# A change to a kernel

A Trainium2 kernel in Tile. Each change is traced through the code before it is run; then its result is given, and at the end why.

## The inputs

From the reference program:

~~~python
D_MODEL = 1024
BATCH = 1
SEQ = 256
DEPTH = 1
CHUNK = 64
EPS = 1e-6
RWKV_HEAD = 64
RWKV_HEADS = 8
RWKV_WIDTH = RWKV_HEADS * RWKV_HEAD
DECAY_LORA = 64
ICLR_LORA = 64
GATE_LORA = 128
GN_EPS = 64e-5
MLSTM_HEADS = 4
MLSTM_DK = 64
MLSTM_DV = 128
MLSTM_QK = MLSTM_HEADS * MLSTM_DK
MLSTM_WIDTH = MLSTM_HEADS * MLSTM_DV
CONV_WIDTH = 4
GATE_SOFTCAP = 15.0
MIX_WIDTH = RWKV_WIDTH + MLSTM_WIDTH
RWKV_COLS = 3 * RWKV_WIDTH + DECAY_LORA + ICLR_LORA + GATE_LORA
MLSTM_COLS = 2 * MLSTM_QK + 2 * MLSTM_WIDTH + 2 * MLSTM_HEADS
IN_COLS = RWKV_COLS + MLSTM_COLS
N_GROUPS = 4
EXPERTS_PER_GROUP = 8
N_EXPERTS = N_GROUPS * EXPERTS_PER_GROUP
TOP_K = 2
D_EXPERT = 256
DEPTH_2 = 2
N_EVEN = (DEPTH_2 + 1) // 2
N_ODD = DEPTH_2 // 2
GLA_HEADS = 4
GLA_DK = 64
GLA_DV = 128
GLA_RANK = 16
GLA_TAU = 16.0
GLA_CHUNK = 64
GLA_QK = GLA_HEADS * GLA_DK
GLA_V = GLA_HEADS * GLA_DV
SWA_HEADS = 8
SWA_KV_HEADS = 2
SWA_HEAD_DIM = 64
SWA_GROUP = SWA_HEADS // SWA_KV_HEADS
WINDOW = 128
def setup_inputs(seed=0):
    out = dict(first_inputs(seed))
    for name, value in second_inputs(seed + 1).items():
        if name != "x":
            out[name + "_2"] = value
    return out
def setup_inputs(seed=0):
    import zlib
    import numpy as np
    out = dict(_drawn_inputs(seed))
    spreads = {}
    factors = {'ada_b': 4.535,
     'mix_norm_w': 8.0,
     'rwkv_w_up': 25.304,
     'rwkv_k_k': 200.0,
     'rwkv_k_a': 4.478,
     'rwkv_gn_w': 64.0,
     'rwkv_gn_b': 200.0,
     'mlstm_conv_b': 200.0,
     'mlstm_i_b': 64.0,
     'mlstm_hn_w': 64.0,
     'ffn_norm_w': 34.528,
     'moe_b_group': 64.0,
     'moe_b_router': 64.0,
     'final_norm_w': 2.718,
     'gla_b_gate_2': 8.0,
     'gla_norm_w_2': 23.933,
     'attn_sinks_2': 200.0,
     'rwkv_w0': 8.0,
     'mlstm_conv_w': 8.0,
     'mlstm_f_b': 8.0,
     'ada_b_2': 2.956,
     'rel_bias_2': 20.594,
     'pool_scale_2': 5.947}
    for name, (base, spread) in spreads.items():
        noise = np.random.default_rng([zlib.crc32(name.encode()), seed]).standard_normal(out[name].shape)
        drawn = base * np.exp(spread * noise) if base else spread * noise
        out[name] = __import__('jax').numpy.asarray(drawn.astype(out[name].dtype))
    for name, factor in factors.items():
        out[name] = (out[name] * factor).astype(out[name].dtype)
    return out
~~~

## The kernel

This version passes the check below. Parts that the changes do not touch are left out, as marked.

~~~python
from contextlib import ExitStack
import numpy as np
import concourse.bass as bass
import concourse.tile as tile
from concourse import mybir
from concourse._compat import with_exitstack
F32 = mybir.dt.float32
F32R = mybir.dt.float32r
BF16 = mybir.dt.bfloat16
U32 = mybir.dt.uint32
I32 = mybir.dt.int32
AF = mybir.ActivationFunctionType
ALU = mybir.AluOpType
AX = mybir.AxisListType
PSUM = bass.MemoryType.PSUM
T = 256
D = 1024
EPS = 1e-6
GN_EPS = 64e-5
DECAY = float(np.exp(-0.5))
NEG = -1e30
LEVELS = (16, 32)
NWSLOT = 8
NSPLIT = 3
LOAD = 2.91
NT4 = 28
CAP = 32
MOE_AHEAD = 12
ENDS = 3
FB, KO = 1, 1
FA, F1, KA = 1, 0, 1
G1 = 1
PA, PB, PF = (0, 1, 2), (), (6, 6)
BIG1, BIG2 = (), (0,)
XO = 1
W8 = 2
W9 = 0
XS = 1
LD = 1
W7 = 2
E4N, E5N, E6, EP, AH = 2, 0, 2, 1, 3
# ... lines 42 to 48 stand in the diff
R5 = 0
R6 = 0
E5 = 3
GM = -1
VC = 2
WA = 9
EX = 1
CAT = (0, 1)
REUSE = 28
W1 = 4
W2 = 2
W3 = 0
W4 = 0
HB = 0
LB = 0
E3 = 0
E4 = 0
W5 = 0
W6 = 0
N1 = 99
E1, E2 = 9, 4
BAND = 143
VEC_ROWS = [
    ("rwkv_mu", 14), ("rwkv_w0", 4), ("rwkv_a0", 4), ("rwkv_k_k", 4),
    ("rwkv_k_a", 4), ("rwkv_r_k", 4), ("rwkv_gn_w", 4), ("rwkv_gn_b", 4), ("mlstm_conv_w", 16),
    ("mlstm_conv_b", 4), ("mlstm_hn_w", 4),
    ("norm_w_2", 32), ("gla_b_gate_2", 2), ("gla_norm_w_2", 1), ("pool_scale_2", 8),
    ("final_norm_w", 8), ("final_norm_w_2", 8),
]
VEC_OFF = {}
_o = 0
for _n, _r in VEC_ROWS:
    VEC_OFF[_n] = _o
    _o += _r
assert _o <= 128
def shape_constants():
    parts = []
    off = {}
    def put(name, a):
        a = np.asarray(a, np.float32)
        full = np.zeros((128, a.shape[1]), np.float32)
        full[: a.shape[0]] = a
        off[name] = (sum(p.shape[1] for p in parts), a.shape[1])
        parts.append(full)
    i = np.arange(128)
    j64 = np.arange(64)
    put("ident", np.eye(128))
    same = (i[:, None] // 64 == i[None, :] // 64).astype(np.float32)
    put("hsel", (i[:, None] // 64 == np.arange(2)[None, :]).astype(np.float32))
    put("late", np.zeros((128, 0)))
    rst = np.ones((128, T), np.float32)
    rst[:, ::64] = 0.0
    put("reset64", rst)
    put("negmask", np.where(i[:, None] <= np.arange(T)[None, :], 0.0, NEG))
    put("triu", (i[:, None] <= i[None, :]).astype(np.float32))
    put("striu", (i[:, None] < i[None, :]).astype(np.float32))
    put("iota32", np.broadcast_to(np.arange(32), (128, 32)))
    put("slots", np.broadcast_to(np.where(np.arange(32) < CAP, np.arange(32), -7), (128, 32)))
    put("quarter", (i[:, None] // 32 == np.arange(4)[None, :]).astype(np.float32))
    dist = np.arange(128)
    big = 16 + (np.log(np.maximum(dist, 1) / 16.0) / np.log(8.0) * 16).astype(np.int32)
    bucket = np.where(dist < 16, dist, np.minimum(big, 31))
    put("ident_rev", np.eye(128)[::-1])
    put("first", np.zeros((128, 0)))
    put("bd", same)
    put("bdc", np.eye(128) - same / 64.0)
    s = (i % 64)[:, None]
    t = j64[None, :]
    strict = (t > s).astype(np.float32)
    incl = (t >= s).astype(np.float32)
    put("mask_si", np.concatenate([strict, incl], 1))
    put("eye64", (t == s).astype(np.float32))
    low = np.arange(16)[None, :] > np.arange(16)[:, None]
    put("neg_low16", np.broadcast_to(-low.astype(np.float32).reshape(1, 256), (128, 256)))
    for l in LEVELS:
        put(f"lev{l}", ((s // (2 * l) == t // (2 * l)) & (s // l < t // l)).astype(np.float32))
    put("buckets", (np.arange(32)[:, None] == bucket[None, :]).astype(np.float32))
    put("gla_mask", incl)
    put("pool", np.zeros((128, 0)))
    for w in (2, 4, 8, 16):
        t = np.arange(BAND)[None, :]
        d = t - i[:, None]
        win = ((d >= 0) & (d < w)).astype(np.float32)
        put(f"band{w}", win / np.float32(w) - (d == 0))
        t = t[:, :16]
        put(f"head{w}", win[:, :16] / np.minimum(t + 1, w).astype(np.float32) - (d[:, :16] == 0))
    return np.concatenate(parts, 1), off
CONST, COFF = shape_constants()
NEARLY, NLATE, NCONST = (COFF[n][0] for n in ("late", "first", "pool"))
class Net:
    def __init__(self, ctx, tc, I, const, out, dbg=None):
        self.tc, self.nc, self.I, self.out = tc, tc.nc, I, out
        self.dbg = dbg or {}
        self.cpool = ctx.enter_context(tc.tile_pool(name="const", bufs=1))
        self.wpool = ctx.enter_context(tc.tile_pool(name="wslots", bufs=NWSLOT))
        self.spool = ctx.enter_context(tc.tile_pool(name="wsplit", bufs=NSPLIT))
        self.tpool = ctx.enter_context(tc.tile_pool(name="work", bufs=NT4))
        self.mpool = ctx.enter_context(tc.tile_pool(name="misc", bufs=2))
# ... lines 147 to 153 stand in the diff
        self.vectors = N1
    def mm(self, out, lhsT, rhs, **kw):
        n = 1
        for d in out.shape[1:]:
            n *= d
        self.now += max(n * (4 if rhs.dtype == F32 else 1) / 2400.0, 0.055) * self.mm_scale
        return self.nc.tensor.matmul(out, lhsT, rhs, **kw)
    def later(self, name, gen, lane=0):
        self.lanes[lane].append((name, gen))
    def step(self, lane):
        name, gen = self.lanes[lane][0]
        if next(gen, None) is None:
            self.done.add(name)
            self.lanes[lane].pop(0)
    def mark(self, s):
        if "marks" in self.dbg:
            self.dbg["marks"].append((round(self.now, 1), round(self.loaded, 1), s))
    def arrival(self):
        n = len(self.freed) - NWSLOT
        return max(self.loaded, self.freed[n] if n >= 0 else 0.0) + LOAD
    def fill(self, gap):
        end = self.now + gap
        self.side_step()
        n = 0
        while self.now < end:
# ... lines 179 to 184 stand in the diff
                self.turns += 1
            elif loaded:
                self.step(1)
                self.vectors -= 1
                self.turns = 0
            else:
                break
        self.now = max(self.now, end)
    def side_step(self):
        if self.side and next(self.side, None) is None:
            self.side = None
    def warm(self, n, after=None):
        if n:
            p = self.ps("pwarm")
            if after is not None:
                self.mm(p[0:after.shape[1], 0:1], after, self.ones[:, 0:1], start=True, stop=True)
            for _ in range(n):
                self.nc.tensor.matmul(p.rearrange("p (k n) -> p k n", k=4), self.ident_r,
                                      self.ident_r[:, None, :].to_broadcast([128, 4, 128]), start=True, stop=True)
    def more(self, n):
        for _ in range(n):
            if self.lanes[1]:
# ... lines 207 to 213 stand in the diff
        st = ExitStack()
        for i in ins:
            st.enter_context(self.tc.issue_after(getattr(i, "ins", i)))
        return st
    def dump(self, name, t, idx=None):
        if name in self.dbg:
            d = self.dbg[name]
            self.nc.gpsimd.dma_start(d if idx is None else d[idx], t)
    def dump_x(self, name):
        for a in range(2):
            self.dump(name, self.x[a], (slice(None), a))
    def c(self, name):
        o, n = COFF[name]
        return self.cs[:, o:o + n] if o < NLATE else self.first[:, o - NLATE:o - NLATE + n]
    res, half_ins, big = {}, {}, False
    def ps(self, name, tag="mm"):
        return self.psum.tile([128, 512], F32, name=name, tag=tag, bufs={"mm": 7, "ada": 1}[tag])
    def t4(self, name, dt=F32):
        return self.tpool.tile([128, 1024], dt, name=name, tag="t4")
    def t1(self, name, n=256, dt=F32, bufs=2):
        return self.mpool.tile([128, n], dt, name=name, tag=f"t{n}", bufs=bufs)
    def vec(self, name, j=0):
        o = VEC_OFF[name] + j
        return self.vcol[:, o:o + 1]
    def slot(self):
        self.loaded = self.arrival()
        self.freed.append(self.loaded)
        return self.wpool.tile([128, 2048], F32, name="w", tag="w")
    def used(self, waits=True):
        self.freed[-1] = max(self.now, self.loaded + 2.0)
        if waits:
            self.now = self.freed[-1]
    def split(self, w, perm=None):
        nc = self.nc
        h, l = (self.t4(n, F32R) if self.big else self.spool.tile([128, 1024], F32R, name=n, tag=n) for n in ("wh", "wl"))
        if perm is None:
            nc.scalar.copy(h, w)
            self.split_ins = nc.vector.tensor_sub(l, w, h)
        else:
            (src, dst), n = perm, 1024 // 512
            for i in range(n):
                s = slice(i * 512, (i + 1) * 512)
                nc.scalar.copy(dst(h[:, s]), src(w[:, s]))
                nc.vector.tensor_sub(dst(l[:, s]), src(w[:, s]), dst(h[:, s]))
        return h, l
    def setup(self):
        nc, I = self.nc, self.I
        cp = self.cpool
        ccol = cp.tile([128, 2, 8], F32, name="ccol")
        nc.scalar.dma_start(ccol[:, 0], I["c"].rearrange("o (p j) -> p (o j)", j=8))
        nc.scalar.dma_start(ccol[:, 1], I["c_2"].rearrange("o (p j) -> p (o j)", j=8))
        self.x = [self.t4("x") for _ in range(2)]
        for a in range(2):
            nc.scalar.dma_start(self.x[a], I["x"][0, a * 128:(a + 1) * 128])
        self.cs = cp.tile([128, NLATE], F32, name="cs")
        nc.scalar.dma_start(self.cs[:, :NEARLY], self.const_ap[:, :NEARLY])
        bias_rows = self.t4("bias_rows")
        self.bias_rows = bias_rows[0:36, 0:512]
        nc.scalar.dma_start(self.bias_rows[0:12, :], I["ada_b"].rearrange("o (r q) -> (o r) q", q=512))
        nc.scalar.dma_start(self.bias_rows[12:36, :], I["ada_b_2"].rearrange("l s (r q) -> (l s r) q", q=512))
        p = self.ps("pbias")
        for q in range(4):
            nc.tensor.transpose(p[:, q * 36:(q + 1) * 36], self.bias_rows[:, q * 128:(q + 1) * 128],
                                self.c("ident")[0:36, 0:36])
        self.ident_r = cp.tile([128, 128], F32R, name="ident_r")
        nc.vector.tensor_copy(self.ident_r, self.c("ident"))
        self.biasT = cp.tile([128, 4, 36], F32, name="biasT")
        nc.vector.tensor_copy(self.biasT, p[:, 0:144].rearrange("p (q r) -> p q r", q=4))
        self.mixw = bias_rows[0:8, 640:768]
        nc.scalar.dma_start(self.mixw, I["mix_norm_w"].rearrange("o (r q) -> (o r) q", q=128))
        self.fnr = bias_rows[0:8, 768:896]
        nc.scalar.dma_start(self.fnr, I["ffn_norm_w"].rearrange("o (r q) -> (o r) q", q=128))
        vr = self.vr = bias_rows[:, 512:640]
        nc.vector.memset(vr[64:128, :], 0.0)
        one = cp.tile([128, 1], F32, name="one")
        nc.vector.memset(one, 1.0)
        self.ones = one.to_broadcast([128, 128])
        self.mhalf = cp.tile([128, 1], F32, name="mhalf")
        nc.vector.memset(self.mhalf, -0.5)
        sg = cp.tile([128, 2, 8], F32, name="csg")
# ... lines 294 to 299 left out
        nc, I = self.nc, self.I
# ... lines 301 to 378 left out
    def ada_load(self, srcs, k):
        n = 2048 // len(srcs)
        w = self.slot()
        for i, ap in enumerate(srcs):
            self.nc.sync.dma_start(w[:, i * n:(i + 1) * n], ap.rearrange("(p j) n -> j p n", j=8)[k])
        self.small_loads()
        return w
    def ada_steps(self, which, srcs, rows, name, out, rowwise=False):
        nc = self.nc
        acc = self.ps("pada", "ada")
        for k in range(8):
            w = self.ada_load(srcs, k)
            for j in range(4):
                nc.tensor.matmul(acc[32 * j:32 * j + 32, :], self.csil[:, which, k:k + 1].to_broadcast([128, 32]),
                                 w[:, j * 512:(j + 1) * 512], start=(k == 0), stop=(k == 7))
            self.used()
            self.now += 1.0
            if k < 7:
                yield 2.9
        self.ada_cols(acc, rows, name, out, rowwise)
        yield 2.9
    def ada_half(self, half, m):
        nc = self.nc
        acc = self.ps("pada", "ada")
        src = self.I["ada_w"][0][:, 0:2048].rearrange("(p j) (s h n) -> h p j s n", j=8, s=2, h=2)[half]
        W = []
        for k in range(0, 8, 2):
            w = self.slot().rearrange("p (j s n) -> p j s n", j=2, s=2)
            for j in range(2):
                nc.sync.dma_start(w[:, j], src[:, k + j])
            if half == 0:
                self.small_loads()
            W.append(w)
        yield
        for k, v in zip(range(0, 8, 2), W):
            for j in range(2):
                for s in range(2):
                    r = 64 * s + 32 * j
                    nc.tensor.matmul(acc[r:r + 32, :], self.csil[:, 0, k + j:k + j + 1].to_broadcast([128, 32]),
                                     v[:, j, s], start=(k == 0), stop=(k == 6))
            yield
        t = self.t4("adas")
        s = t[:, 0:512]
        nc.vector.tensor_copy(s, acc)
        p = self.ps("padt")
        for q in range(4):
            nc.tensor.transpose(p[:, q * 128:(q + 1) * 128], s[:, q * 128:(q + 1) * 128], self.c("ident"))
        mh = m.rearrange("p (i h q) -> p h q i", i=2, h=2)[:, half]
        nc.vector.tensor_add(mh, p.rearrange("p (q r) -> p q r", r=128)[:, :, 0:128:64], self.biasT[:, :, half:4:2])
        nc.vector.tensor_add(mh, mh, p.rearrange("p (q r) -> p q r", r=128)[:, :, 32:128:64])
    def ada_cols(self, p, rows, name, out, rowwise=False):
        nc = self.nc
        t = self.t4("adas")
        s = t[:, 0:512]
        nc.vector.tensor_copy(s, p)
        m = out["m"] = self.cpool.tile([128, 16], F32, name=name)
        p = self.ps("padt")
        for q in range(4):
            nc.tensor.transpose(p[:, q * 128:(q + 1) * 128], s[:, q * 128:(q + 1) * 128], self.c("ident"))
        for i, r0 in enumerate(rows):
            nc.vector.tensor_add(m[:, 8 * i:8 * i + 8].rearrange("p (j q) -> p q j", q=4),
                                 p.rearrange("p (q r) -> p q r", r=128)[:, :, 64 * i:64 * i + 64:32],
                                 self.biasT[:, :, r0:r0 + 2])
        if rowwise:
            m = out["rows"] = self.cpool.tile([128, 16], F32, name=name + "r")
            for b in range(2):
                p = self.ps("padt")
                for i in range(4):
                    nc.tensor.transpose(p[0:64, i * 128:(i + 1) * 128], s[:, 4 * b + i:512:8], self.c("ident"))
                pv = p.rearrange("p (i r) -> p i r", r=128)
                for j in range(4):
                    o, q = (j // 2) * 8 + 4 * b, slice(64 * (j % 2), 64 * (j % 2) + 64)
                    nc.vector.tensor_copy(m[q, o:o + 4], pv[0:64, :, 32 * j])
            nc.vector.tensor_add(m, m, self.bias8.rearrange("p s j -> p (s j)"))
    def vector_sum(self, which, srcs):
        nc = self.nc
        acc = None
        for k in range(8):
            w = self.ada_load(srcs, k)
            acc = w if acc is None else acc
            self.used(False)
            ck = self.csil[:, which, k:k + 1]
            for h in range(VC):
                s = slice(h * 2048 // VC, (h + 1) * 2048 // VC)
                if k == 0:
                    nc.vector.tensor_scalar(acc[:, s], w[:, s], ck, None, op0=ALU.mult)
# ... lines 465 to 471 stand in the diff
    def ada_vector(self, which, srcs, rows, name, out):
        p = yield from self.vector_sum(which, srcs)
        self.ada_cols(p, rows, name, out)
    def gate_rows(self, l, out):
        nc, I = self.nc, self.I
        p = yield from self.vector_sum(1, [I["ada_w_2"][l, s][:, 2048:3072] for s in range(2)])
        t = self.t4("grow")
        s, f = t[:, 0:512], t[:, 512:1024]
        for j in range(4):
            nc.gpsimd.dma_start(s[32 * j:32 * j + 32],
                              I["ada_b_2"][l, j // 2:j // 2 + 1, 2048 + 512 * (j % 2):2560 + 512 * (j % 2)].to_broadcast([32, 512]))
        nc.vector.tensor_add(s, s, p)
        if l == 1:
            for j in range(2):
                nc.gpsimd.dma_start(f[32 * j:32 * j + 32], I["pool_scale_2"][:, 512 * j:512 * j + 512].to_broadcast([32, 512]))
            nc.vector.tensor_mul(s[0:64], s[0:64], f[0:64])
        d = out["d"] = self.dpool.tile([4, 512], F32, name=f"gate_d{l}")
        for j in range(4):
            nc.gpsimd.dma_start(d[j:j + 1], s[32 * j:32 * j + 1])
    def gate_load(self, d, half, name):
        g = self.t4(name)
        for j in range(2):
            r = 2 * half + j
            self.nc.sync.dma_start(g[:, j * 512:(j + 1) * 512], d[r:r + 1].to_broadcast([128, 512]))
        return g
    def rows_of(self, m, name):
        g = self.t4(name)
        for i in range(2):
            p = self.ps("pgate")
            for j in range(4):
                o = 4 * i + j
                self.mm(p[:, j * 128:(j + 1) * 128], m[:, o:o + 1].to_broadcast([128, 128]), self.c("ident"),
                        start=True, stop=True)
            self.nc.scalar.copy(g[:, i * 512:(i + 1) * 512], p)
        return g
    def ada_gate(self, m, half, name):
        return self.rows_of(m[:, 8 * half:8 * half + 8], name)
    def vecs(self, name, n=8):
        return self.vcol[:, VEC_OFF[name]:VEC_OFF[name] + n]
    def combine(self, m, wname, w0, name):
        sc = self.cpool.tile([128, 8], F32, name=name)
        o = VEC_OFF[wname] + w0
        self.nc.vector.scalar_tensor_tensor(sc, m[:, 8:16], 1.0, self.vcol[:, o:o + 8], op0=ALU.add, op1=ALU.mult)
        return sc
    def ss(self):
        return self.mpool.tile([128, 3, 2], F32, name="ss", tag="ss")
    def squares(self, ss, a, c, x, junk=None, first=True):
        if junk is None:
            junk = self.t4("junk")[:, :x.shape[1]]
        self.sq_ins = self.nc.scalar.activation(junk, x, AF.Square, accum_out=ss[:, c, a:a + 1])
        if c == 0 and first:
            self.first_half(ss[:, 0, a:a + 1])
    def first_half(self, v):
        self.nc.vector.tensor_scalar(v, v, 1.0 / D, EPS, op0=ALU.mult, op1=ALU.add)
    def add_mean(self, ss, a, c, v):
        self.nc.vector.scalar_tensor_tensor(v, ss[:, c, a:a + 1], 1.0 / D, ss[:, 0, a:a + 1], op0=ALU.mult, op1=ALU.add)
    def rstd(self, ss, a):
        v = self.mpool.tile([128, 1], F32, name="msq", tag="msq")
        self.add_mean(ss, a, 1, v)
        r = self.mpool.tile([128, 1], F32, name="rstd", tag="rstd", bufs=4)
        self.rsqrt(r, v)
        self.msq = v
        return r
    def normed(self, ss):
        xn = [self.t4("xn") for _ in range(2)]
        for a in range(2):
            r = self.rstd(ss, a)
            n = 512 if a and XS else 1024
            i = self.nc.vector.tensor_scalar(xn[a][:, 0:n], self.x[a][:, 0:n], r, None, op0=ALU.mult)
            if n < 1024:
                j = self.nc.scalar.activation(xn[a][:, n:], self.x[a][:, n:], AF.Copy, scale=r)
                self.norm_ins = [i, j]
            else:
                self.norm_ins = [i, self.sq_ins]
        return xn
    def turn(self, xn, parts=1):
        banks = [self.ps("ptr") for _ in range(4)]
        n = 8 // parts
        for i in range(2 * parts):
            a = i % 2
# ... lines 552 to 624 left out
    def ahead(self, n=1):
        while len(self.pieces) < n and self.jobs:
            p = next(self.jobs[0], None)
# ... lines 628 to 641 left out
        for _ in range(n // 128):
# ... lines 643 to 672 left out
        for _ in gen:
# ... lines 674 to 693 left out
    def rwkv_prep(self, lora, kg, S):
# ... lines 695 to 704 left out
        for _ in range(2):
            next(kg)
# ... lines 707 to 792 left out
    def rwkv_core(self, S):
# ... lines 794 to 876 left out
        for j in range(1, 15):
# ... lines 878 to 883 left out
            if j % 5 == 4:
                next(chore, None)
# ... lines 886 to 906 left out
        for cp in range(2):
# ... lines 908 to 913 left out
            next(chore, None)
# ... lines 915 to 921 left out
        for li, lev in enumerate(LEVELS):
# ... lines 923 to 928 left out
            next(chore, None)
            for cp in range(2):
# ... lines 931 to 936 left out
                next(chore, None)
                self.fill(0.35)
        for _ in chore:
            pass
        vt, bk, kk = t512["v"], t512["bt"], t512["kt"]
        W = []
# ... lines 943 to 1012 left out
        p = [self.ps("py") for _ in range(2)]
# ... lines 1014 to 1132 left out
    def mlstm_core(self, S):
        nc = self.nc
        m = lambda n, w=8: self.mpool.tile([128, 2, w], F32, name=n, tag=n, bufs=1)
        while "mg" not in self.done:
# ... lines 1137 to 1163 left out
        at = m("ga", 4)
# ... lines 1165 to 1184 left out
        while not {"mqk", "mv"} <= self.done:
# ... lines 1186 to 1254 left out
        if self.gate is not None and a not in self.res:
# ... lines 1256 to 1302 left out
        nc, I = self.nc, self.I
# ... lines 1304 to 1326 left out
    def route(self, ss, scale, shift):
# ... lines 1328 to 1422 left out
        for _ in range(NWSLOT - 4):
            next(self.expert_loads)
# ... lines 1425 to 1477 left out
        nc, tc, I = self.nc, self.tc, self.I
# ... lines 1479 to 1542 left out
    def moe_loads(self):
        nc, I = self.nc, self.I
        self.moe_w = {}
        self.moe_free = {"w": NWSLOT, "t4": MOE_AHEAD - NSPLIT, "split": NSPLIT}
        for n, (kind, e) in enumerate(self.moe_order()):
            first = n < 4 + MOE_AHEAD
            order = ("w",) if WA <= n < WA + 4 else ("t4", "split") if first else ("w", "t4", "split") if n < REUSE else ("w",)
            while True:
                pool = next((o for o in order if self.moe_free[o]), None)
# ... lines 1552 to 1556 left out
            W = I["moe_w_" + kind][0, e]
# ... lines 1558 to 1581 left out
        w, _ = self.moe_w[kind, e]
        return w[half]
    def moe_done(self, *keys):
        for k in keys:
            self.moe_free[self.moe_w.pop(k)[1]] += 1
        while any(self.moe_free.values()):
            if next(self.expert_loads, self) is self:
# ... lines 1589 to 1591 left out
    def moe(self, S, consts):
# ... lines 1593 to 1645 left out
        for g in range(8):
# ... lines 1647 to 1649 left out
            with self.behind(quad(g, 0, "gate", p)):
# ... lines 1651 to 1655 left out
                if g == 7:
                    next(consts)
# ... lines 1658 to 1686 left out
        nc, I = self.nc, self.I
# ... lines 1688 to 1727 left out
    def attn_first(self, *ins):
        W = self.I["attn_w_in_2"][0]
# ... lines 1730 to 1737 left out
    def attn_in(self, H, S):
        nc, I = self.nc, self.I
        W = I["attn_w_in_2"][0]
# ... lines 1741 to 1809 left out
        self.later("gqk", self.chan_steps(512, H, qk))
        self.later("gv", values())
        self.later("gg", gate())
# ... lines 1813 to 1817 left out
        at = self.t4("gat")
# ... lines 1819 to 1953 left out
        live = {}
# ... lines 1955 to 1980 left out
    def mlp(self, H, ss, last, then=lambda: None):
# ... lines 1982 to 1984 left out
        for g in range(9):
# ... lines 1986 to 1998 left out
            for _ in range(4):
                if self.lanes[1] and g > 0:
                    with self.behind(self.mod_ins):
                        self.step(1)
# ... lines 2003 to 2030 left out
                        self.mm(o, ph[:, ts], h[:, cs], start=(q == 1 and i == 0), stop=False, skip_group_check=q is not None)
                        self.mm(o, ph[:, ts], l[:, cs], start=False, stop=False, skip_group_check=q is not None)
                        self.mm(o, pl[:, ts], h[:, cs], start=False, stop=(i == ENDS - 1), skip_group_check=q is not None)
                    self.add_gated(o, a, c, ss, q)
    def pool_load(self):
        I = self.I
        n = CONST.shape[1] - NCONST
        self.band = self.t4("band")[:, 0:n]
        self.nc.sync.dma_start(self.band, self.const_ap[:, NCONST:])
        w = self.pool_w = self.slot()
        self.nc.sync.dma_start(w.rearrange("p (g k n) -> p g k n", g=4, k=2),
                               I["pool_w_2"][0].rearrange("g (k p) n -> p g k n", p=128))
    def pool_mixer(self, xn, scale, ss):
        nc = self.nc
        w = self.pool_w
        WS = self.pool_parts
        with self.behind(*self.norm_ins):
            self.early(E6)
            if not WS:
                WS = [self.split(w[:, s * 1024:(s + 1) * 1024]) for s in range(2)]
        banks = {}
        hh, hl = [self.t4("hh", F32R) for _ in range(2)], [self.t4("hl", F32R) for _ in range(2)]
        cst = lambda n: self.band[:, COFF[n][0] - NCONST:COFF[n][0] - NCONST + COFF[n][1]]
        wins = {}
        def pooled(gi, a):
            win = (2, 4, 8, 16)[gi]
            band, head = cst(f"band{win}"), cst(f"head{win}")
            p = wins[gi] = self.ps("pwin") if a == 0 else wins[gi]
            for i in range(2):
                c = slice((2 * gi + i) * 128, (2 * gi + i + 1) * 128)
                o = p[:, i * T:(i + 1) * T]
                if a == 0:
                    self.mm(o[:, 0:16], xn[0][:, c], head, start=(i == 0), stop=True, skip_group_check=True)
                    self.mm(o[:, 16:BAND], xn[0][:, c], band[:, 16:], start=False, stop=False, skip_group_check=True)
                else:
                    self.mm(o[:, 128:T], xn[1][:, c], band[:, 0:128], start=False, stop=True, skip_group_check=True)
            if a == 0:
                return
            for i in range(2):
                k = 2 * gi + i
                s = slice((k % 4) * T, (k % 4 + 1) * T)
                nc.scalar.activation(hh[k // 4][:, s], p[:, i * T:(i + 1) * T], AF.Copy, scale=scale[:, k:k + 1])
                nc.vector.scalar_tensor_tensor(hl[k // 4][:, s], p[:, i * T:(i + 1) * T], scale[:, k:k + 1],
                                               hh[k // 4][:, s], op0=ALU.mult, op1=ALU.subtract)
        def product(gi, a):
            c = gi // 2
            if gi % 2 == 0:
                banks[c, a] = self.ps("ppl")
            for kc in range(2):
                o = (gi % 2 * 2 + kc) * 256
                h, l = (t[:, o:o + 256] for t in WS[c])
                ts = slice(o + a * 128, o + a * 128 + 128)
                ob = banks[c, a][:, (gi % 2) * 256:(gi % 2 + 1) * 256]
                self.mm(ob, hh[c][:, ts], h, start=(kc == 0 and gi % 2 == 0), stop=False, skip_group_check=True)
                self.mm(ob, hh[c][:, ts], l, start=False, stop=False, skip_group_check=True)
                self.mm(ob, hl[c][:, ts], h, start=False, stop=(kc == 1), skip_group_check=True)
            if gi % 2:
                self.add_gated(banks[c, a], a, c, ss)
        for gi in range(4):
            pooled(gi, 0)
        for gi in range(6):
            if gi < 4:
                pooled(gi, 1)
            if gi > 1:
                product(gi - 2, 0)
        for gi in range(4):
            product(gi, 1)
    def ada1(self, a, b, name, out, rowwise=False):
        W = self.I["ada_w"][0]
        srcs = [W[:, 1024 * a:1024 * a + 1024], W[:, 1024 * b:1024 * b + 1024]] if b != a + 1 else \
            [W[:, 1024 * a:1024 * a + 2048]]
        def steps():
            yield from self.ada_steps(0, srcs, [2 * a, 2 * b], name, out, rowwise)
            if rowwise:
                self.route_weights(out["m"])
                yield 1.0
        self.later(name, steps(), lane=1)
    def ada2(self, l, s, name, out):
        W = self.I["ada_w_2"][l, s]
        r = 12 + 6 * (2 * l + s)
# ... lines 2111 to 2121 stand in the diff
        self.setup()
        m = self.cpool.tile([128, 16], F32, name="ada_m")
        gen = self.ada_half(0, m)
        self.setup_rest()
        next(gen), next(gen)
        ss = self.ss()
        for a in range(2):
            for c in range(2):
                self.squares(ss, a, c, self.x[a][:, c * 512:(c + 1) * 512])
        xt = self.turn(self.normed(ss))
        self.all(gen)
        W = I["w_in"][0]
        for half in range(2):
            for c0, n in ((1536, 256), (512, 512)):
                self.cols(W, c0, n, kcs=range(4 * half, 4 * half + 4))
        for c0, n in ((0, 512), (1024, 512), (1792, 512), (2304, 512), (2816, 512)):
            self.cols(W, c0, n)
        self.ahead(1)
        p = self.ps("pvec")
        nc.tensor.transpose(p[:, 0:8], self.mixw, self.c("ident")[0:8, 0:8])
        mw = self.cpool.tile([128, 8], F32, name="mix_w")
        nc.vector.tensor_copy(mw, p[:, 0:8])
        sc = self.cpool.tile([128, 8], F32, name="sc_m")
        H, S = [], {}
        def modulate(half):
            o = slice(4 * half, 4 * half + 4)
            nc.vector.scalar_tensor_tensor(sc[:, o], m[:, 8:16][:, o], 1.0, mw[:, o], op0=ALU.add, op1=ALU.mult)
            H.extend(self.modulate(xt[2 * half:2 * half + 2], sc[:, o], m[:, o], F1))
        modulate(0)
        self.warm(9)
        gen = self.ada_half(1, m)
        lora, k = self.mixer_steps("lora", 256, 12, H, S), self.mixer_steps("k", 512, 4, H, S)
        for _ in range(4):
            next(lora)
        next(gen)
        for _ in range(2):
            next(k)
        self.all(gen)
        modulate(1)
        self.warm(9)
        for _ in range(2):
            next(k)
        self.setup_vectors()
        M = {}
        self.later("mg", self.mlstm_gates(H, M))
        self.later("r", self.mixer_steps("r", 512, 0, H, S))
        self.later("v", self.mixer_steps("v", 512, 8, H, S))
        self.later("mqk", self.mlstm_qk(H, M))
        self.later("mv", self.mlstm_v(H, M))
        self.later("mo", self.mlstm_o(H, M))
        self.ada1(2, 5, "g1", A["g1"])
        self.ada1(3, 4, "f", A["f"], rowwise=True)
        self.ada2(0, 0, "ada00", A["00"])
        self.ada2_gates(0, "gates20", A["g20"])
        self.ada2(0, 1, "ada01", A["01"])
        self.mark("H")
        self.side = self.mlstm_core(M)
        self.rwkv_prep(lora, k, S)
        self.mark("prep")
        print("CORE", self.now, self.arrival(), [n for l in self.lanes for n,_ in l])
        Y = self.rwkv_core(S)
        print("ENDCORE", self.now, self.arrival(), [n for l in self.lanes for n,_ in l], self.side)
        self.mark("core")
        self.vectors = 99
        self.expert_loads = self.moe_loads()
        consts = self.attn_consts()
        def experts(n):
            for _ in range(n):
                next(self.expert_loads)
        S["gate"]()
        experts(E1)
        next(consts)
        while self.side:
            self.fill(0)
        self.dump("ym", M["out"])
        HH, banks = [None, M["parts"]], {}
        self.later("pom", self.out_proj_half(I["w_out"][0], HH, 1, banks, True))
        yr = self.rwkv_out(S, Y)
        self.dump("yr", yr)
        self.mark("out")
# ... lines 2202 to 2204 left out
        next(consts)
# ... lines 2206 to 2214 left out
        print("DONE", sorted(self.done), [n for l in self.lanes for n,_ in l], self.now, self.arrival())
# ... lines 2216 to 2247 left out
        next(consts)
        self.warm(W2, sx[:, 1])
        self.need("ada00")
# ... lines 2251 to 2270 left out
        self.later("po", self.out_proj_half(I["attn_w_out_2"][0], HH, 1, banks, True))
# ... lines 2272 to 2287 left out
        self.later("gates21", self.gate_rows(1, A["g21"]), lane=1)
# ... lines 2289 to 2349 left out
~~~

## The check

Each version is built for the chip and then run in the instruction-level simulator with its race detector on. The run must end, and the outputs must be finite and agree with the reference within bounds. A version can fail by a data race, a semaphore race, a deadlock, NaN or inf, wrong values, a read of memory that it has not written, or a refusal by the build. The simulator fills memory that was never written with NaN and refuses most reads of bytes that still belong to an earlier tile. Tile gives a tile its slot at its first write; tiles of one tag take their slots in the order in which the code first writes them, while other ready work may be reordered; a deadlock over slots is found when the kernel is built. The race detector takes semaphore waits and drains, with what follows from them, as order. Queue order serves between TensorE's matmuls and transposes, except in the row-tile case below; on another engine it does not order a compute instruction's write after an earlier compute instruction's read, whatever the distance. It also counts as data races, when nothing orders them, two engines on one PSUM bank and 32-partition quadrant, reads included; two matmuls from different row tiles of one tiling mode into one bank and quadrant; and two Pool instructions in which different Q7 cores both read or both write the same 16 partitions, the cores being counted from each operand's start partition. A wait on an engine's compute instruction covers its earlier compute instructions. Most reads of SBUF or PSUM bytes last written under another tensor's name are refused, padding included.

## Change 1, to the kernel above

~~~diff
--- before.py
+++ after.py
@@ -42,7 +42,7 @@
 SM, SO = 1, 1
 PM, PO = "ada", "mm"
 R1 = 0
-RATIO = 3
+RATIO = 2
 R2 = 4
 R3 = 8
 R4 = 3
@@ -147,7 +147,7 @@
         self.psum = ctx.enter_context(tc.tile_pool(name="psum", bufs=1, space=PSUM))
         self.dpool = ctx.enter_context(tc.tile_pool(name="scratch", bufs=1, space=bass.MemoryType.DRAM))
         self.const_ap = const
-        self.lanes, self.done = [[], []], set()
+        self.lanes, self.done = [[], [], []], set()
         self.now, self.loaded, self.freed, self.mm_scale = 0.0, 0.0, [], 1.0
         self.jobs, self.pieces, self.small = [], [], []
         self.urgent, self.turns, self.side = ("mg", "r"), 0, None
@@ -179,6 +179,8 @@
             n += 1
             if n % 3 == 0:
                 self.side_step()
+            if self.lanes[2] and not (self.lanes[0] and self.lanes[0][0][0] in self.urgent) and self.arrival() + 2.0 <= self.now:
+                self.step(2)
             loaded = self.lanes[1] and self.vectors > 0 and self.arrival() + 2.0 <= self.now
             if self.lanes[0] and not (loaded and self.turns >= RATIO and self.lanes[0][0][0] not in self.urgent):
                 self.step(0)
@@ -207,7 +209,7 @@
                 self.step(1)
     def need(self, *names):
         for n in names:
-            lane = next((i for i in range(2) if any(m == n for m, _ in self.lanes[i])), None)
+            lane = next((i for i in range(3) if any(m == n for m, _ in self.lanes[i])), None)
             while n not in self.done:
                 self.step(lane)
     def behind(self, *ins):
@@ -465,7 +467,7 @@
                 else:
                     nc.vector.scalar_tensor_tensor(acc[:, s], w[:, s], ck, acc[:, s], op0=ALU.mult, op1=ALU.add)
             yield 2.9
-        p = self.ps("pada", "ada")
+        p = self.ps("pada")
         for j in range(4):
             self.mm(p[32 * j:32 * j + 32, :], self.ones[:, 0:32], acc[:, j * 512:(j + 1) * 512], start=True, stop=True)
         return p
@@ -2111,11 +2113,11 @@
         def steps():
             yield from (self.ada_vector if (l, s) != (0, 1) else self.ada_steps)(1, [W[:, 0:2048]], [r, r + 2], name, out)
             out["sc"] = self.combine(out["m"], "norm_w_2", (2 * l + s) * 8, name + "s")
-        self.later(name, steps(), lane=1)
+        self.later(name, steps(), lane=2 if name == "ada00" else 1)
     def ada2_gates(self, l, name, out):
         r = 12 + 12 * l + 4
         srcs = [self.I["ada_w_2"][l, s][:, 2048:3072] for s in range(2)]
-        self.later(name, self.ada_vector(1, srcs, [r, r + 6], name, out), lane=1)
+        self.later(name, self.ada_vector(1, srcs, [r, r + 6], name, out), lane=2)
     def run(self):
         nc, I = self.nc, self.I
         A = {n: {} for n in ("m", "g1", "f", "00", "g20", "01", "10", "g21", "11")}
~~~

### Trace

1. The diff, in order.
 - `RATIO = 2`: when `fill` gives lane 1 its turn.
 - `self.lanes` gains a third list.
 - `fill` gains a conditional `self.step(2)` before `loaded` is computed.
 - `need` searches three lanes instead of two.
 - `vector_sum` takes `p` from PSUM tag "mm" (7 banks) instead of "ada" (1 bank); shape and slices are unchanged.
 - `ada00` and `gates20` go to lane 2. Lane 1 initially keeps `g1`, `f` and `ada01`.

2. `RATIO`. Lane 0 steps unless `loaded and self.turns >= RATIO` with a non-urgent front. With 2, lane 1 steps after two lane 0 turns rather than three. This happens only in Python: it alters the code order of loads and matmuls. The dependencies are derived from the resulting order, so a changed order is not a missing wait.

3. Lane list and `step`. `step(2)` reads `self.lanes[2][0]`, and the new condition starts with `self.lanes[2] and`, so an empty list is never indexed. `need` has `range(3)`, so a name in lane 2 gives `lane = 2`. For `need("ada00")`, `ada00` is at the front of lane 2, because it is queued before `gates20`, so the loop `while n not in self.done` steps it until `done` has it.

4. Can `fill` loop for ever? `vector_sum` calls `self.used(False)`, which leaves `now` alone, so a load step of `step(2)` alone makes no progress in time. In the same trip either lane 0 steps, or lane 1 steps, or `break` is reached. Each `slot()` also raises `loaded` by at least 2.91, so `arrival() + 2.0 <= self.now` soon fails for lane 2. The loop has no new endless path of its own.

5. `while self.side: self.fill(0)` never enters the inner loop, since `end = self.now`; it only calls `side_step`. The side generator has `while not {"mqk", "mv"} <= self.done:`. If lane 0 had not finished `mv` by then, would this spin? Lane 2 loads push `loaded` forward and could make lane 0's modelled waits longer; `RATIO` also shifts turns. The fills inside the core and the calls before this loop are left out in part, so how far lane 0 gets is not decided by printed lines. It remains a possibility, not a finding.

6. The generator itself. `vector_sum` for `ada00`: k=0 loads w0, `acc = w0`, and VC=2 halves of 1024 columns are scaled in place. k=1 loads w1 and adds it into `acc`; k=4 is the same; k=7 adds the last and yields 2.9. The next step writes four matmuls, copies, transposes, and then runs `out["sc"] = self.combine(...)`. Yielded values are not None, so `step` marks it done only at the end. Then `gates20` runs in the same way.

7. "w" slots, 8 of them. Does another stream between the steps break `acc`? `acc` is a live tile held until its last matmul, so it cannot be handed out. Each later w of lane 2 is loaded and consumed in the same step. Lane 2 holds one accumulator at a time, since `gates20` starts only after `ada00` pops. Of lane 1's first three, `g1` and `f` use `ada_steps`, and `ada01` does too by `(l, s) != (0, 1)`; each loads and uses one slot per step. So these three and lane 2 together carry one "w" accumulator across yields, leaving 7 for pieces and transient loads.

8. If `ada00` is unfinished when `moe_loads` begins, does that make a cycle? `moe_free["w"]` counts 8, which ignores an accumulator. `experts(E1)` is n = 0..8; with WA=9 the first nine go to "t4" or "split", not "w". The next four, n = 9..12, are "w". Those four expert slots plus one accumulator are five of eight. A later eighth expert load would have to wait for the release of an earlier expert tile. The remaining expert code is left out; it cannot be closed fully, though lane 2 now runs beside lane 1 rather than behind `g1` and `f`, which tends to finish `ada00` earlier.

9. PSUM. `ada_steps` holds the single "ada" bank from k=0 to the copy after k=7. Were lane 2 still to ask for "ada" between k=3 and k=4 of `g1`, its first write would wait on matmuls of `g1` that come later in code. The hunk in `vector_sum` moves it: `p = self.ps("pada")` takes tag "mm", so that cycle is absent.

10. Does "mm" now run short? `ada_cols` copies `p` to `s`, then writes `padt`, also "mm". The transposes into `padt` read `s`, so `p` can be released by `nc.vector.tensor_copy(s, p)` before `padt` needs its bank. The pair needs one spare bank at a time, which is what `padt` alone needed at the end of `ada00` or `gates20`. For `gate_rows` the need is new: one "mm" bank from the matmuls until `nc.vector.tensor_add(s, s, p)`. `gates21` is in lane 1, stepped for instance in `mlp`; the banks held there are left out.

11. Contents of that bank. Four matmuls write `p[32 * j:32 * j + 32, :]`, j = 0..3, each 512 fp32 columns: the whole bank. Each has `start=True`. The Trainium skill's PSUM page says such a first matmul clears bits only over the bank and the quadrants that it writes, and here each quadrant gets one matmul, so nothing is added from the bank's earlier user. All four contract over 128 partitions, so they are column tiles of one row position, not different row tiles. The copy reads only bytes written under this tile. The vector read and the matmuls are ordered by the tile dependency, and two live tiles do not share a bank.

12. Inputs moved earlier. `csil` and `biasT` come from set-up. `combine` reads `self.vcol`; `self.setup_vectors()` is called before any `self.later` in `run`, so it exists. `small_loads` is called in each `ada_load`; the extra lane can only bring those loads forward relative to lane 1's consumers.

13. Consumers. Lane 1's order used to make `ada01` imply `ada00` and `gates20`. That no longer holds. `self.need("ada00")` is printed. The consumer of `A["g20"]` lies in lines left out, so a missing `need("gates20")`, which would raise a KeyError while building, is neither shown nor excluded. `more` steps only lane 1, but `need` and `fill` still reach lane 2.

14. Engine legality: the operands of matmul, copy and `scalar_tensor_tensor` are the same kinds in the same memories; tile names in `cpool` stay distinct ("ada00", "ada00s", "gates20"). No space is added: the PSUM total remains 7 + 1 banks.

15. Weighing. No fault is certain on the printed lines. The possible ones rank as a hang or slot deadlock first (steps 5, 8, 10), then a build exception at `A["g20"]` (step 13). The riskiest new access is the write of `p` while lane 1 holds its accumulator, and it is closed by `p = self.ps("pada")` with tag "mm". The forecast is that this version passes.

Verdict before the run: it passes the check (chance of passing: 71 in 100).

### Result

The version passed the check.

## Why change 1 passed

A near version deadlocked:

~~~text
DeadlockException: Deadlock detected!
Tile pada_1211 (needed by I-1212, InstMatmult from kernel.py::160) is waiting for a slot of tag 'ada' of pool 'psum' (bufs=1); all of that tag's slots are held by pada_802.
Tile wh_1920 (needed by I-1922, InstTensorCopy from kernel.py::252) is waiting for a slot of tag 'wh' (without tag= or offset=, a tile's tag is its name) of pool 'wsplit' (bufs=3); all of that tag's slots are held by wh_1562, wh_1797, wh_1858.
[cut]
~~~

From that version to this one:

~~~diff
--- before.py
+++ after.py
@@ -468,5 +468,5 @@
                     nc.vector.scalar_tensor_tensor(acc[:, s], w[:, s], ck, acc[:, s], op0=ALU.mult, op1=ALU.add)
             yield 2.9
-        p = self.ps("pada", "ada")
+        p = self.ps("pada")
         for j in range(4):
             self.mm(p[32 * j:32 * j + 32, :], self.ones[:, 0:32], acc[:, j * 512:(j + 1) * 512], start=True, stop=True)
~~~

The risk is one PSUM bank wanted by two interleaved streams. `ada_steps` takes `acc = self.ps("pada", "ada")` and yields after each of k=0 to 6, so it holds the only "ada" bank (`"ada": 1`) until `ada_cols` copies it after k=7. The change moves `ada00` and `gates20` to lane 2, and `fill` can call `self.step(2)` between two lane 1 steps.

In the near version `vector_sum` still asked for `self.ps("pada", "ada")`. Its message shows exactly that: pada_1211, needed by matmul I-1212, waits for the single 'ada' slot held by pada_802. The holder is likely a half-done `ada_steps`, whose remaining matmuls are written later in code. The release needs those later matmuls, and the build found that they could not go ahead of the waiter; the cut message does not show what held them back. The wh_1920 wait is likely a consequence: matmuls that read the held `wh` tiles may stand behind I-1212.

Here `p = self.ps("pada")` draws from the seven "mm" banks. No yield stands between its first matmul and the copy `s, p` that frees it, and that copy precedes `padt`. In the kernel before the change, one lane 1 ran these generators one after another, so the single bank sufficed.

On a chip. No chip run of this version is shown, and a pass in the simulator leaves that open.

The trace in hindsight. The forecast was right. Step 9 decided it: it named the bank cycle and the line that removes it, and the near version's message confirms that cycle. Step 10 rightly adds that `p` can be freed before `padt`.

Step 8 rested on left-out lines: which printed or hidden call takes expert loads 9 to 12 is not shown, and that `ada00` finishes earlier is a guess.

The pass settles, for this build, the doubts of step 5 (a spin in the side generator), step 8 (a "w" slot cycle), step 10 (too few "mm" banks, with `gates21` included) and step 13 (a missing `A["g20"]` entry).

To carry over. When a change lets a second generator run between the steps of one that holds a PSUM tile across its yields, check that no tile of the same tag with too few bufs is first written in between. The code's `bufs` and the order of first writes decide it.
